# Routing-weight stage: first trip of the row-building and product loops taken out of the loop, waits regrouped

A Trainium2 kernel in raw Bass, reviewed for correctness before it was run.

## The reference

~~~python
import math
import jax, jax.numpy as jnp
from jax import lax
import numpy as np
D_MODEL = 1024
BATCH = 1
SEQ = 512
DEPTH = 1
DEC_BATCH = 8
DEC_SEQ = 1
PAST_LEN = 1024
PAGE_SIZE = 128
N_HEADS = 8
HEAD_DIM = 64
N_KV_HEADS = 2
ATT_WIDTH = N_HEADS * HEAD_DIM
IDX_HEADS = 8
IDX_DIM = 64
TOPK_MAX = 256
Q_BLOCK = 128
N_BUCKETS = 32
MAX_EXACT = N_BUCKETS // 2
MAX_DISTANCE = 128
HG_HEADS = 4
HG_DK = 128
HG_DV = 128
HG_KEY_WIDTH = HG_HEADS * HG_DK
HG_VAL_WIDTH = HG_HEADS * HG_DV
HG_CHUNK = 64
PEER_HEADS = 8
PEER_NKEYS = 128
PEER_EXPERTS = PEER_NKEYS * PEER_NKEYS
PEER_DQ = 256
PEER_TOPK = 16
PEER_BLOCK = 256
PLE_DIM = 256
EPS = 1e-6
IN_SPLITS = (ATT_WIDTH, N_KV_HEADS * HEAD_DIM, N_KV_HEADS * HEAD_DIM,
             IDX_HEADS * IDX_DIM, IDX_DIM, IDX_HEADS,
             HG_KEY_WIDTH, HG_KEY_WIDTH, HG_VAL_WIDTH, HG_VAL_WIDTH,
             D_MODEL, D_MODEL)
IN_WIDTH = sum(IN_SPLITS)
kernel_name = 'dsa_hgrn2_peer_hybrid_step'
def rmsnorm(x, g):
    xf = x.astype(jnp.float32)
    y = xf * lax.rsqrt(jnp.mean(xf * xf, axis=-1, keepdims=True) + EPS)
    return (y * g.astype(jnp.float32)).astype(x.dtype)
def rel_bucket(dist):
    n = jnp.maximum(dist, 0)
    nf = jnp.maximum(n, 1).astype(jnp.float32)
    large = MAX_EXACT + (jnp.log(nf / MAX_EXACT) / math.log(MAX_DISTANCE / MAX_EXACT)
                         * (N_BUCKETS - MAX_EXACT)).astype(jnp.int32)
    large = jnp.minimum(large, N_BUCKETS - 1)
    return jnp.where(n < MAX_EXACT, n, large)
rows_gather = jax.vmap(lambda a, i: a[i])
def index_topk(qi, wi, ki, qpos, topk):
    s = jnp.einsum('bqhd,bld->bqhl', qi.astype(jnp.float32), ki.astype(jnp.float32)) * IDX_DIM ** -0.5
    score = jnp.einsum('bqh,bqhl->bql', wi.astype(jnp.float32), jax.nn.relu(s))
    causal = jnp.arange(ki.shape[1], dtype=jnp.int32)[None, :] <= qpos[:, None]
    score = jnp.where(causal[None], score, -jnp.inf)
    _, idx = lax.top_k(score, topk)
    valid = idx <= qpos[None, :, None]
    return idx, valid
def sparse_attend(q, kg, vg, idx, valid, qpos, rel_bias):
    B, Q = q.shape[:2]
    G = N_HEADS // N_KV_HEADS
    qg = q.reshape(B, Q, N_KV_HEADS, G, HEAD_DIM).astype(jnp.float32)
    logits = jnp.einsum('bqcgd,bqncd->bqcgn', qg, kg.astype(jnp.float32)) * HEAD_DIM ** -0.5
    bucket = rel_bucket(qpos[None, :, None] - idx)
    bias = rel_bias.astype(jnp.float32)[bucket]
    bias = bias.reshape(B, Q, -1, N_KV_HEADS, G).transpose(0, 1, 3, 4, 2)
    logits = jnp.where(valid[:, :, None, None, :], logits + bias, -jnp.inf)
    p = jax.nn.softmax(logits, axis=-1)
    o = jnp.einsum('bqcgn,bqncd->bqcgd', p, vg.astype(jnp.float32))
    return o.reshape(B, Q, ATT_WIDTH).astype(q.dtype)
def attn_prompt(q, k, v, qi, ki, wi, rel_bias):
    B, T = q.shape[:2]
    topk = min(TOPK_MAX, T // 4)
    nb = T // Q_BLOCK
    def blk(a):
        return a.reshape((B, nb, Q_BLOCK) + a.shape[2:]).swapaxes(0, 1)
    qpos = jnp.arange(T, dtype=jnp.int32).reshape(nb, Q_BLOCK)
    def one(args):
        qb, qib, wib, pos = args
        idx, valid = index_topk(qib, wib, ki, pos, topk)
        kg = rows_gather(k, idx)
        vg = rows_gather(v, idx)
        return sparse_attend(qb, kg, vg, idx, valid, pos, rel_bias)
    out = lax.map(one, (blk(q), blk(qi), blk(wi), qpos))
    return out.swapaxes(0, 1).reshape(B, T, ATT_WIDTH)
def attn_sample(q, k_new, v_new, qi, ki_new, wi, cache_k, cache_v, cache_kidx, page_table, rel_bias):
    DB, T = q.shape[:2]
    past = page_table.shape[1] * PAGE_SIZE
    topk = min(TOPK_MAX, (past + T) // 4)
    ki_past = cache_kidx[page_table].reshape(DB, past, IDX_DIM)
    ki_all = jnp.concatenate([ki_past.astype(ki_new.dtype), ki_new], axis=1)
    qpos = past + jnp.arange(T, dtype=jnp.int32)
    idx, valid = index_topk(qi, wi, ki_all, qpos, topk)
    is_past = (idx < past)[..., None, None]
    pidx = jnp.minimum(idx, past - 1)
    phys = rows_gather(page_table, pidx // PAGE_SIZE)
    off = pidx % PAGE_SIZE
    nidx = jnp.clip(idx - past, 0, T - 1)
    kg = jnp.where(is_past, cache_k[phys, off].astype(k_new.dtype), rows_gather(k_new, nidx))
    vg = jnp.where(is_past, cache_v[phys, off].astype(v_new.dtype), rows_gather(v_new, nidx))
    return sparse_attend(q, kg, vg, idx, valid, qpos, rel_bias)
def hgrn2_scan(q, k, v, logf, S0, chunk):
    B, T, H, DK = q.shape
    DV = v.shape[-1]
    n = T // chunk
    def blk(a):
        return a.reshape((B, n, chunk) + a.shape[2:]).swapaxes(0, 1)
    tri = jnp.tril(jnp.ones((chunk, chunk), dtype=bool))
    def step(S, args):
        qc, kc, vc, lf = args
        b = jnp.cumsum(lf, axis=1)
        rel = b[:, :, None] - b[:, None, :]
        decay = jnp.exp(jnp.where(tri[None, :, :, None, None], rel, -jnp.inf))
        A = jnp.einsum('bthd,btshd,bshd->bhts', qc, decay, kc)
        o = (jnp.einsum('bhts,bshv->bthv', A, vc)
             + jnp.einsum('bthd,bhdv->bthv', qc * jnp.exp(b), S))
        bl = b[:, -1]
        S = (jnp.exp(bl)[..., None] * S
             + jnp.einsum('bshd,bshv->bhdv', kc * jnp.exp(bl[:, None] - b), vc))
        return S, o
    S, o = lax.scan(step, S0, (blk(q), blk(k), blk(v), blk(logf)))
    return o.swapaxes(0, 1).reshape(B, T, H, DV), S
def hgrn2_branch(hq, hf, hi, hg, lb, g_hgrn, S0):
    B, T = hq.shape[:2]
    f32 = jnp.float32
    lbh = lb.reshape(HG_HEADS, HG_DK)
    q = hq.reshape(B, T, HG_HEADS, HG_DK).astype(f32)
    f = lbh + (1.0 - lbh) * jax.nn.sigmoid(hf.reshape(B, T, HG_HEADS, HG_DK).astype(f32))
    v = hi.reshape(B, T, HG_HEADS, HG_DV).astype(f32)
    chunk = math.gcd(T, HG_CHUNK)
    o, S = hgrn2_scan(q, 1.0 - f, v, jnp.log(f), S0, chunk)
    o = rmsnorm(o, g_hgrn).reshape(B, T, HG_VAL_WIDTH)
    return (o * jax.nn.silu(hg.astype(f32))).astype(hq.dtype), S
def peer(x, wq, subkeys, u, v):
    N = x.shape[0]
    pad = (-N) % PEER_BLOCK
    xp = jnp.pad(x, ((0, pad), (0, 0))).reshape(-1, PEER_BLOCK, D_MODEL)
    f32 = jnp.float32
    def one(xb):
        qh = (xb @ wq).reshape(PEER_BLOCK, PEER_HEADS, 2, PEER_DQ // 2).astype(f32)
        s1 = jnp.einsum('nhd,kd->nhk', qh[:, :, 0], subkeys[0].astype(f32))
        s2 = jnp.einsum('nhd,kd->nhk', qh[:, :, 1], subkeys[1].astype(f32))
        v1, i1 = lax.top_k(s1, PEER_TOPK)
        v2, i2 = lax.top_k(s2, PEER_TOPK)
        cand = (v1[..., :, None] + v2[..., None, :]).reshape(PEER_BLOCK, PEER_HEADS, PEER_TOPK * PEER_TOPK)
        sc, ci = lax.top_k(cand, PEER_TOPK)
        e = (jnp.take_along_axis(i1, ci // PEER_TOPK, axis=-1) * PEER_NKEYS
             + jnp.take_along_axis(i2, ci % PEER_TOPK, axis=-1))
        g = jax.nn.softmax(sc, axis=-1)
        ue = u[e]
        ve = v[e]
        a = jax.nn.gelu(jnp.einsum('nd,nhkd->nhk', xb, ue, preferred_element_type=f32), approximate=False)
        return jnp.einsum('nhk,nhkd->nd', (g * a).astype(x.dtype), ve).astype(x.dtype)
    return lax.map(one, xp).reshape(-1, D_MODEL)[:N]
def decoder_layer(x, p, S0, attn_fn, lb, g_mix, w_in, w_branch_a, w_branch_b, w_out, g_hgrn,
                  g_ffn, peer_wq, peer_subkeys, peer_u, peer_v, g_ple, w_ple_gate, w_ple_proj):
    B, T, _ = x.shape
    h = rmsnorm(x, g_mix)
    offs = np.cumsum(IN_SPLITS)[:-1].tolist()
    aq, ak, av, iq, ik, iw, hq, hf, hi, hg, za, zb = jnp.split(h @ w_in, offs, axis=-1)
    q = aq.reshape(B, T, N_HEADS, HEAD_DIM)
    k = ak.reshape(B, T, N_KV_HEADS, HEAD_DIM)
    v = av.reshape(B, T, N_KV_HEADS, HEAD_DIM)
    qi = iq.reshape(B, T, IDX_HEADS, IDX_DIM)
    wi = iw * IDX_HEADS ** -0.5
    att = attn_fn(q, k, v, qi, ik, wi)
    hgo, S = hgrn2_branch(hq, hf, hi, hg, lb, g_hgrn, S0)
    mix = jax.nn.sigmoid(za) * (att @ w_branch_a) + jax.nn.sigmoid(zb) * (hgo @ w_branch_b)
    x = x + mix @ w_out
    x = x + peer(rmsnorm(x, g_ffn).reshape(B * T, D_MODEL), peer_wq, peer_subkeys, peer_u, peer_v).reshape(B, T, D_MODEL)
    x = x + jax.nn.sigmoid(rmsnorm(x, g_ple) @ w_ple_gate) * (p @ w_ple_proj)
    return x, k, v, ik, S
def setup_inputs(seed: int = 0) -> dict:
    key = jax.random.key(seed)
    ks = jax.random.split(key, 32)
    f32 = jnp.float32
    n_pages = PAST_LEN // PAGE_SIZE
    n_used = DEC_BATCH * n_pages
    n_phys = n_used + max(1, n_used // 4)
    def nrm(k, shape, scale=1.0):
        return jax.random.normal(k, shape, f32) * scale
    def gain(k, shape):
        return 1.0 + 0.1 * jax.random.normal(k, shape, f32)
    page_table = jax.random.permutation(ks[0], n_phys)[:n_used].reshape(DEC_BATCH, n_pages).astype(jnp.int32)
    return {
        'x_prompt': nrm(ks[1], (BATCH, SEQ, D_MODEL)),
        'x_sample': nrm(ks[2], (DEC_BATCH, DEC_SEQ, D_MODEL)),
        'cache_k': nrm(ks[3], (DEPTH, n_phys, PAGE_SIZE, N_KV_HEADS, HEAD_DIM)),
        'cache_v': nrm(ks[4], (DEPTH, n_phys, PAGE_SIZE, N_KV_HEADS, HEAD_DIM)),
        'cache_kidx': nrm(ks[5], (DEPTH, n_phys, PAGE_SIZE, IDX_DIM)),
        'state_hgrn': nrm(ks[6], (DEPTH, DEC_BATCH, HG_HEADS, HG_DK, HG_DV), 0.5),
        'page_table': page_table,
        'p_prompt': nrm(ks[7], (DEPTH, BATCH, SEQ, PLE_DIM)),
        'p_sample': nrm(ks[8], (DEPTH, DEC_BATCH, DEC_SEQ, PLE_DIM)),
        'g_mix': gain(ks[9], (DEPTH, D_MODEL)),
        'w_in': nrm(ks[10], (DEPTH, D_MODEL, IN_WIDTH), D_MODEL ** -0.5),
        'w_branch_a': nrm(ks[11], (DEPTH, ATT_WIDTH, D_MODEL), ATT_WIDTH ** -0.5),
        'w_branch_b': nrm(ks[12], (DEPTH, HG_VAL_WIDTH, D_MODEL), HG_VAL_WIDTH ** -0.5),
        'w_out': nrm(ks[13], (DEPTH, D_MODEL, D_MODEL), D_MODEL ** -0.5),
        'g_hgrn': gain(ks[14], (DEPTH, HG_DV)),
        'lb_logits': nrm(ks[15], (DEPTH + 1, HG_KEY_WIDTH), 0.5),
        'rel_bias': nrm(ks[16], (N_BUCKETS, N_HEADS), 0.5),
        'g_ffn': gain(ks[17], (DEPTH, D_MODEL)),
        'peer_wq': nrm(ks[18], (DEPTH, D_MODEL, PEER_HEADS * PEER_DQ), D_MODEL ** -0.5),
        'peer_subkeys': nrm(ks[19], (DEPTH, 2, PEER_NKEYS, PEER_DQ // 2), (PEER_DQ // 2) ** -0.5),
        'peer_u': nrm(ks[20], (DEPTH, PEER_EXPERTS, D_MODEL), D_MODEL ** -0.5),
        'peer_v': nrm(ks[21], (DEPTH, PEER_EXPERTS, D_MODEL), PEER_HEADS ** -0.5),
        'g_ple': gain(ks[22], (DEPTH, D_MODEL)),
        'w_ple_gate': nrm(ks[23], (DEPTH, D_MODEL, D_MODEL), D_MODEL ** -0.5),
        'w_ple_proj': nrm(ks[24], (DEPTH, PLE_DIM, D_MODEL), PLE_DIM ** -0.5),
        'g_final': gain(ks[25], (D_MODEL,)),
    }
def reference(x_prompt, x_sample, cache_k, cache_v, cache_kidx, state_hgrn, page_table, p_prompt, p_sample,
              g_mix, w_in, w_branch_a, w_branch_b, w_out, g_hgrn, lb_logits, rel_bias, g_ffn,
              peer_wq, peer_subkeys, peer_u, peer_v, g_ple, w_ple_gate, w_ple_proj, g_final):
    lb_all = jnp.cumsum(jax.nn.softmax(lb_logits.astype(jnp.float32), axis=0), axis=0)
    xp, xs = x_prompt, x_sample
    kp_l, vp_l, kip_l, sp_l = [], [], [], []
    ks_l, vs_l, kis_l, ss_l = [], [], [], []
    for i in range(DEPTH):
        lw = (g_mix[i], w_in[i], w_branch_a[i], w_branch_b[i], w_out[i], g_hgrn[i], g_ffn[i],
              peer_wq[i], peer_subkeys[i], peer_u[i], peer_v[i], g_ple[i], w_ple_gate[i], w_ple_proj[i])
        attn_p = lambda q, k, v, qi, ki, wi: attn_prompt(q, k, v, qi, ki, wi, rel_bias)
        attn_s = lambda q, k, v, qi, ki, wi: attn_sample(q, k, v, qi, ki, wi, cache_k[i], cache_v[i],
                                                         cache_kidx[i], page_table, rel_bias)
        S0p = jnp.zeros((xp.shape[0], HG_HEADS, HG_DK, HG_DV), jnp.float32)
        xp, kp, vp, kip, Sp = decoder_layer(xp, p_prompt[i], S0p, attn_p, lb_all[i], *lw)
        xs, kss, vss, kis, Ss = decoder_layer(xs, p_sample[i], state_hgrn[i].astype(jnp.float32), attn_s, lb_all[i], *lw)
        kp_l.append(kp); vp_l.append(vp); kip_l.append(kip); sp_l.append(Sp.astype(state_hgrn.dtype))
        ks_l.append(kss); vs_l.append(vss); kis_l.append(kis); ss_l.append(Ss.astype(state_hgrn.dtype))
    y_prompt = rmsnorm(xp, g_final)
    y_sample = rmsnorm(xs, g_final)
    return (y_prompt, y_sample, jnp.stack(kp_l), jnp.stack(vp_l), jnp.stack(kip_l), jnp.stack(sp_l),
            jnp.stack(ks_l), jnp.stack(vs_l), jnp.stack(kis_l), jnp.stack(ss_l))
_drawn_inputs = setup_inputs
def setup_inputs(seed=0):
    import zlib
    import numpy as np
    out = dict(_drawn_inputs(seed))
    spreads = {}
    factors = {'g_ple': 3.216}
    for name, (base, spread) in spreads.items():
        noise = np.random.default_rng([zlib.crc32(name.encode()), seed]).standard_normal(out[name].shape)
        drawn = base * np.exp(spread * noise) if base else spread * noise
        out[name] = __import__('jax').numpy.asarray(drawn.astype(out[name].dtype))
    for name, factor in factors.items():
        out[name] = (out[name] * factor).astype(out[name].dtype)
    return out
~~~

## The kernel before

This version passed the check below.

Parts that the change does not touch are left out, as marked.

~~~python
from contextlib import ExitStack
import math
import numpy as np
import concourse.bass as bass
from concourse import mybir
F32 = mybir.dt.float32
U32 = mybir.dt.uint32
I32 = mybir.dt.int32
ALU = mybir.AluOpType
ACT = mybir.ActivationFunctionType
X = mybir.AxisListType.X
P = 128
D = 1024
DC = D // P
TP = 512
NT = TP // P
TS = 8
N = TP + TS
HALF = N // 2
HD = 64
NH = 8
NQ = NH * HD // P
HG = 4
CH = 32
NCH = TP // CH
PAST = 1024
PG = 128
NPG = PAST // PG
L = PAST + 1
TOPP = min(256, TP // 4)
TOPS = min(256, L // 4)
SK = TP + P
REV = PAST + P
NB = 32
PH = 8
PK = 16
SLOT = PH * PK
E1 = 128
SENT = -3.0e38
LOW = -1.0e38
OFF = -1.0e30
EPS = 1e-6
AQ, AK, IQ, HQ, HGT, HF, ZA, ZB, MT = 0, 4, 5, 9, 13, 17, 21, 29, 37
TB = 130
NBLK = N // TB
def halves(ap):
    return ap.rearrange("p (j n) -> p j n", j=2)
class Alloc:
    def __init__(self, nc, ctx):
        self.nc, self.ctx = nc, ctx
    def sb(self, name, shape, dt=F32):
        return self.ctx.enter_context(self.nc.sbuf_tensor(name, shape, dt))
    def ps(self, name, shape):
        return self.ctx.enter_context(self.nc.psum_tensor(name, shape, F32))
    def sem(self, name):
        return self.nc.alloc_semaphore(name)
# ... lines 57 to 96 left out
def constants(nc, a, I, c):
    s_c, s_c2, s_d = a.sem("const_made"), a.sem("bias_row_set"), a.sem("const_loaded")
    with nc.Block() as block:
        @block.gpsimd
        def _(pool):
# ... lines 102 to 131 left out
            link(nc.gpsimd.affine_select(out=c.selT[:, :], in_=c.selT[:, :], compare_op=ALU.is_ge, fill=0.0,
                                         base=NH - 1, pattern=[[NH, TS]], channel_multiplier=-1))
            link(nc.gpsimd.iota(c.iota[:, :], pattern=[[1, P]], base=0, channel_multiplier=0,
                                allow_small_or_imprecise_dtypes=True))
        @block.sync
        def _(sp):
# ... lines 138 to 146 left out
def project(nc, I, O, c, h, proj, ikT, vtok, hitok, iwtok):
    RING = 4
    with ExitStack() as ctx:
# ... lines 150 to 161 left out
        TT = NT + 1
        @block.sync
        def _(sp):
# ... lines 165 to 167 left out
            sp.dma_start(wik[:, :, :], I["w_ik"]).then_inc(s_wi, 16)
            with sp.Fori(1, MT // RING) as i:
                for r in range(RING):
                    sp.wait_ge(s_pp, (i - 1) * RING + r + 1)
# ... lines 172 to 183 left out
        def _(pe):
# ... lines 185 to 203 left out
            for r in range(RING):
                tile(r, 16, max(0, r - 1))
            with pe.Fori(1, MT // RING) as i:
                for r in range(RING):
                    tile(r, i * 16 + 16, i * RING + r - 1)
# ... lines 209 to 217 left out
        def _(dve):
            for t in range(TT):
# ... lines 220 to 223 left out
                nc.vector.tensor_copy(hitok[0:m, t, 196:512], pt[0:m, t % 2, 1, 0:316])
                nc.vector.tensor_scalar(iwtok[0:m, t, :], pt[0:m, t % 2, 1, 316:324], NH ** -0.5, None,
                                        ALU.mult).then_inc(s_ct, 1)
            dve.wait_ge(s_ik, 1)
# ... lines 228 to 230 left out
        def _(act):
            def evacuate(m, r, func):
                act.wait_ge(s_pp, m + 1)
                nc.scalar.activation(halves(proj[:, m, :]), pp[:, r, :, 0:HALF], func).then_inc(s_cp, 1)
            with act.Fori(0, (HF - 1) // 2) as i:
                for r in range(2):
                    evacuate(i * 2 + r, r, ACT.Identity)
            evacuate(HF - 1, 0, ACT.Identity)
            with act.Fori(0, (MT - HF) // 2) as i:
                for r in range(2):
                    evacuate(i * 2 + HF + r, (HF + r) % 2, ACT.Sigmoid)
def index_prompt(nc, c, proj, ikT, iwtok, maskp):
    with ExitStack() as ctx:
# ... lines 244 to 248 left out
        m8 = a.sb("ix_max8", [P, 8])
        s_ps, s_rl, s_ac, s_v = (a.sem("ix_" + x) for x in ("product", "relu", "accumulated", "chain"))
        block = ctx.enter_context(nc.Block())
        @block.tensor
        def _(pe):
            n = 0
            for t in range(1, NT):
                S = (t + 1) * P
                for h in range(NH):
# ... lines 258 to 260 left out
                    nc.tensor.matmul(ps[:, n % 4, 0:S], proj[r:r + HD, IQ + h // 2, t * P:(t + 1) * P],
                                     ikT[r:r + HD, 0:S], start=True, stop=True).then_inc(s_ps, 1)
                    n += 1
        @block.scalar
        def _(act):
            n = 0
            for t in range(1, NT):
                S = (t + 1) * P
# ... lines 269 to 276 left out
        def _(dve):
# ... lines 278 to 280 left out
            for t in range(1, NT):
                S = (t + 1) * P
                for h in range(NH):
                    dve.wait_ge(s_rl, n + 1)
                    if h == 0:
                        ins = nc.vector.tensor_scalar(sc[:, 0, 0:S], rl[:, n % 4, 0:S], iwtok[:, t, 0:1], None,
                                                      ALU.mult)
                    else:
# ... lines 289 to 302 left out
def bias_table(nc, c, onehot, rev, scratch, toep):
    with ExitStack() as ctx:
# ... lines 305 to 307 left out
        s_h = a.sem("bias_onehot_loaded")
        s_p, s_c, s_o, s_i = (a.sem("bias_" + x) for x in ("product", "copied", "stored", "loaded"))
        block = ctx.enter_context(nc.Block())
        W = REV // 3
        @block.tensor
        def _(pe):
            pe.wait_ge(s_h, 16)
            for j in range(3):
                last = nc.tensor.matmul(pb[0:NH, j, 0:W], c.rb[:, :], oh[:, j * W:(j + 1) * W],
                                        start=True, stop=True)
            last.then_inc(s_p, 1)
        @block.vector
        def _(dve):
            dve.wait_ge(s_p, 1)
            nc.vector.tensor_copy(rev[:, :].rearrange("h (j w) -> h j w", j=3), pb[0:NH, :, 0:W]).then_inc(s_c, 1)
        @block.sync
        def _(sp):
# ... lines 325 to 328 left out
            sp.wait_ge(s_o, 16)
            src = bass.AP(tensor=scratch.tensor, offset=P - 1, ap=[[SK - 1, P], [P * SK, NH], [1, TP]])
            sp.dma_start(toep[:, :, :], src).then_inc(s_i, 16)
            sp.wait_ge(s_i, 16)
def attend_prompt(nc, c, proj, vtok, maskp, toep, attT):
    with ExitStack() as ctx:
# ... lines 335 to 347 left out
        at = a.sb("at_att", [P, 2, 512])
        s_l, s_b, s_m, s_n, s_e, s_x, s_c, s_o, s_r, s_a, s_t, s_f = (a.sem("at_" + x) for x in (
            "product", "biased", "masked", "negmax_made", "exp", "turned", "turn_copied", "pv", "recip_made",
            "normalised", "att_turned", "att_copied"))
        block = ctx.enter_context(nc.Block())
        work = [(t, m, g) for t in range(NT) for m in range(4) for g in range(2)]
        @block.tensor
        def _(pe):
            def logits(n):
                t, m, g = work[n]
                S = (t + 1) * P
                if n >= 2:
                    pe.wait_ge(s_b, n - 1)
                nc.tensor.matmul(pl[:, n % 2, 0:S], proj[HD * g:HD * g + HD, AQ + m, t * P:S],
                                 proj[HD * g:HD * g + HD, AK, 0:S], start=True, stop=True).then_inc(s_l, 1)
            def turn(n):
                t, m, g = work[n]
# ... lines 365 to 398 left out
        def _(dve):
            def score(n):
                t, m, g = work[n]
                S = (t + 1) * P
# ... lines 403 to 405 left out
                nc.vector.scalar_tensor_tensor(out=lg[:, n % 2, 0:S], in0=pl[:, n % 2, 0:S], scalar=HD ** -0.5,
                                               in1=toep[:, h, u:TP], op0=ALU.mult, op1=ALU.add).then_inc(s_b, 1)
                dve.wait_ge(s_b, n + 1)
                if n >= 2:
                    dve.wait_ge(s_e, n - 1)
# ... lines 411 to 413 left out
                dve.wait_ge(s_m, n + 1)
                nc.vector.tensor_scalar(nm[:, t, h:h + 1], mx[:, t, h:h + 1], -1.0, None, ALU.mult).then_inc(s_n, 1)
            def turned(n):
                t, m, g = work[n]
                S = (t + 1) * P
# ... lines 419 to 443 left out
        def _(act):
            for n, (t, m, g) in enumerate(work):
                S = (t + 1) * P
# ... lines 447 to 452 left out
def sample_attention(nc, I, c, proj, ikT, vtok, iwtok, rev, attT):
    R = TS * NH
    with ExitStack() as ctx:
# ... lines 456 to 487 left out
        def load(eng, src, dst, b, s):
            for g in range(NPG):
                page = eng.value_load(c.small["pages"][0:1, b * NPG + g:b * NPG + g + 1], min_val=0, max_val=79)
                eng.dma_start(dst[:, g, :], src[bass.ds(page, 1), :, :].rearrange("a p n -> p (a n)")).then_inc(s, 16)
        @block.sync
        def _(sp):
# ... lines 494 to 520 left out
        def _(dve):
# ... lines 522 to 527 left out
            for m in range(4):
                for g in range(2):
                    h = m + 4 * g
                    d = qa[:, :, :, :].rearrange("p a b h -> p (a b h)")[HD * g:HD * g + HD, h:h + 72 * 7 + 1:72]
                    nc.vector.tensor_scalar(d, proj[HD * g:HD * g + HD, AQ + m, TP:N], HD ** -0.5, None,
                                            ALU.mult).then_inc(s_q, 1)
            dve.wait_ge(s_wT, 1)
# ... lines 535 to 542 left out
            link(nc.vector.tensor_reduce(mx[:, 0:1], pSf[0:R, 0:L], X, ALU.max))
            nc.vector.tensor_scalar(mx[:, 1:2], mx[:, 0:1], -1.0, None, ALU.mult).then_inc(s_nm, 1)
            dve.wait_ge(s_e, 1)
            link(nc.vector.reciprocal(mx[:, 3:4], mx[:, 2:3]))
            link(nc.vector.tensor_scalar(pr[:, :], pr[:, :], mx[:, 3:4], None, ALU.mult))
            link(nc.vector.tensor_scalar(pn[:, :], c.selT[:, :], pr[:, PAST:L], None, ALU.mult))
            dve.wait_ge(s_tn, 1)
            nc.vector.tensor_copy(pT[:, :, :], pX[:, 0, :].rearrange("p (g r) -> p g r", r=R)).then_inc(s_tc, 1)
# ... lines 551 to 559 left out
        def _(pe):
# ... lines 561 to 574 left out
            for s0, s1 in pieces:
                last = nc.tensor.matmul(pCf[0:TS, s0:s1], wb[:, :], rl[:, s0:s1], start=True, stop=True)
            last.then_inc(s_sc, 1)
            for b in range(TS):
# ... lines 579 to 586 left out
            for s0, s1 in pieces:
                nc.tensor.matmul(pSf[0:R, s0:s1], c.sel_h[:, :, :].rearrange("p a b -> p (a b)"), rev[:, s0:s1],
                                 start=False, stop=False)
                last = nc.tensor.matmul(pSf[0:R, s0:s1], c.sel_b[:, :, :].rearrange("p a b -> p (a b)"), mk[:, s0:s1],
                                        start=False, stop=True)
            last.then_inc(s_pk, 1)
            pe.wait_ge(s_v, 2 * (TOPS // 8) + 4)
# ... lines 594 to 597 left out
            pe.wait_ge(s_tc, 2)
            nc.tensor.matmul(pO[:, 0, 0:R], vtok[0:TS, NT, :], pnT[:, :], start=True, stop=False,
                             skip_group_check=True)
            for b in range(TS):
                pe.wait_ge(s_vl[b % 4], 16 * NPG * (b // 4 + 1))
                for g in range(NPG):
                    last = nc.tensor.matmul(pO[:, 0, b * NH:(b + 1) * NH], vc[:, b % 4, g, :],
                                            pT[:, g, b * NH:(b + 1) * NH], start=False,
                                            stop=(b == TS - 1 and g == NPG - 1), skip_group_check=True)
                last.then_inc(s_ov, 1)
def hgrn(nc, I, O, c, proj, hitok, hgoT):
    M = CH // 2 - 1
    RS = 2 * (P // CH) + 1
    with ExitStack() as ctx:
# ... lines 612 to 622 left out
        AT = a.sb("hg_scores", [P, 2, HG, P])
# ... lines 624 to 631 left out
        s_v, s_a, s_d, s_o = a.sem("hg_dve_chain"), a.sem("hg_act"), a.sem("hg_loaded"), a.sem("hg_stored")
        s_lb, s_f, s_b, s_d1, s_d2, s_w = (a.sem("hg_" + x) for x in (
            "lbdiff", "f_made", "b_made", "mid_diff", "end_diff", "weighted"))
        s_x, s_xc, s_s, s_sc, s_u, s_st, s_oo, s_oc = (a.sem("hg_" + x) for x in (
# ... lines 636 to 641 left out
        with nc.Block() as block:
# ... lines 643 to 662 left out
            def _(dve):
# ... lines 664 to 679 left out
                for h in range(HG):
                    dve.wait_ge(s_a, 2 + h)
                    nc.vector.tensor_tensor_scan(bb[:, h, :], c.reset[:, :], dd[:, h, 0:TP], 0.0, ALU.mult,
                                                 ALU.add).then_inc(s_b, 1)
                for h in range(HG):
                    dve.wait_ge(s_b, h + 1)
                    b = chunks(bb, h)
                    nc.vector.tensor_tensor(chunks(dd, h), b, b[:, :, M:M + 1].to_broadcast([P, NCH, CH]),
# ... lines 688 to 703 left out
        with nc.Block() as block:
            @block.tensor
            def _(pe):
# ... lines 707 to 714 left out
                def kv_of(n):
# ... lines 716 to 718 left out
                    for h in range(HG):
                        last = nc.tensor.matmul(pB[:, n % 2, h * P:(h + 1) * P], k2T[r:r + CH, h, t, :],
                                                hitok[r:r + CH, t, h * P:(h + 1) * P], start=True, stop=True)
                    last.then_inc(s_u, 1)
                def scores(t):
                    if t >= 2:
                        pe.wait_ge(s_sc, t - 1)
                    for h in range(HG):
                        last = nc.tensor.matmul(pA[:, t % 2, h * P:(h + 1) * P], k1[:, h, t * P:(t + 1) * P],
                                                q1[:, h, t * P:(t + 1) * P], start=True, stop=True)
                    last.then_inc(s_s, 1)
                def out(t):
# ... lines 731 to 734 left out
                    for h in range(HG):
                        o = pO[:, t % 2, h * P:(h + 1) * P]
                        nc.tensor.matmul(o, hitok[:, t, h * P:(h + 1) * P], AT[:, t % 2, h, :],
                                         start=True, stop=False, skip_group_check=True)
                        for j in range(P // CH):
                            n = t * (P // CH) + j
                            last = nc.tensor.matmul(o[:, j * CH:(j + 1) * CH], st[:, n % RS, h, :],
                                                    q2[:, h, n * CH:(n + 1) * CH], start=False,
                                                    stop=(j == P // CH - 1), skip_group_check=True)
                    last.then_inc(s_oo, 1)
                for t in range(NT):
# ... lines 746 to 749 left out
                for b in range(TS):
                    if b >= 2:
                        pe.wait_ge(s_vc, b - 1)
                    nc.tensor.matmul(pO[:, 2 + b % 2, :], c.pick[:, b, :], hitok[0:TS, NT, :],
                                     start=True, stop=True).then_inc(s_vb, 1)
                pe.wait_ge(s_ss, TS)
                pe.wait_ge(s_st, NCH * HG)
                for b in range(TS):
                    for h in range(HG):
                        last = nc.tensor.matmul(pB[:, 0, h * TS + b:h * TS + b + 1], ss[:, b, h, :],
                                                proj[:, HQ + h, TP + b:TP + b + 1], start=True, stop=True)
                last.then_inc(s_so, 1)
            @block.vector
            def _(dve):
# ... lines 764 to 791 left out
                for b in range(TS):
# ... lines 793 to 795 left out
                    for h in range(HG):
                        ins = nc.vector.tensor_scalar(kv[:, b % 2, h, :], pO[:, 2 + b % 2, h * P:(h + 1) * P],
                                                      kk[:, h, TP + b:TP + b + 1], None, ALU.mult)
                    ins.then_inc(s_vc, 1)
                    dve.wait_ge(s_vc, b + 1)
# ... lines 801 to 817 left out
        with nc.Block() as block:
# ... lines 819 to 829 left out
            def _(pe):
                for h in range(HG):
# ... lines 832 to 834 left out
                    for j in range(2):
                        last = nc.tensor.matmul(pO[:, 2 * (h % 2) + j, 0:HALF], c.ones[:, :],
                                                sq[:, h, j * HALF:(j + 1) * HALF], start=True, stop=True)
                    last.then_inc(s_ms, 1)
            @block.vector
# ... lines 840 to 851 left out
def merge(nc, I, c, proj, attT, hgoT, x):
    RING = 4
    with ExitStack() as ctx:
# ... lines 855 to 861 left out
        s_w = [a.sem(f"mg_loaded{r}") for r in range(RING)]
        s_p, s_g, s_m, s_o, s_x = (a.sem("mg_" + k) for k in ("products", "gated", "mixed", "out_product", "added"))
        block = ctx.enter_context(nc.Block())
        @block.sync
        def _(sp):
            for n in range(2 * DC):
                if n >= RING:
                    k = n - RING
                    sp.wait_ge(s_p if k < DC else s_o, k % DC + 1)
                src = I["w_ab"][n] if n < DC else I["w_out"][n - DC]
                sp.dma_start(ring[:, n % RING], src).then_inc(s_w[n % RING], 16)
        @block.tensor
        def _(pe):
            for n in range(2 * DC):
                pe.wait_ge(s_w[n % RING], 16 * (n // RING + 1))
                m = n % DC
                if n < DC:
                    if n >= 2:
                        pe.wait_ge(s_g, 2 * (n - 1))
                    for ps, src, k0 in ((pa, attT, 0), (pb, hgoT, 4)):
                        for j in range(2):
                            for k in range(4):
                                last = nc.tensor.matmul(ps[:, n % 2, j, 0:HALF], ring[:, n % RING, k0 + k, :],
                                                        src[:, k, j * HALF:(j + 1) * HALF],
                                                        start=(k == 0), stop=(k == 3))
                    last.then_inc(s_p, 1)
                else:
                    if m == 0:
# ... lines 890 to 899 left out
        def _(dve):
            for m in range(DC):
                dve.wait_ge(s_p, m + 1)
                if m >= 2:
                    dve.wait_ge(s_m, m - 1)
# ... lines 905 to 915 left out
def route(nc, I, c, xn, i1T, i2T, gT):
    RING = 4
    NG = 2 * PH
    TT = NT + 1
    with ExitStack() as ctx:
# ... lines 921 to 925 left out
        s_w = [a.sem(f"rt_loaded{r}") for r in range(RING)]
        s_k, s_p, s_c = a.sem("rt_keys_loaded"), a.sem("rt_product"), a.sem("rt_copied")
        with nc.Block() as block:
            @block.sync
            def _(sp):
                sp.dma_start(sk[:, :, :], I["subkeys"]).then_inc(s_k, 16)
                for n in range(NG):
                    if n >= RING:
                        sp.wait_ge(s_p, n - RING + 1)
                    sp.dma_start(ring[:, n % RING], I["w_q"][n]).then_inc(s_w[n % RING], 16)
            @block.tensor
            def _(pe):
                pe.wait_ge(s_k, 16)
                for n in range(NG):
# ... lines 940 to 942 left out
                    for j in range(2):
                        for k in range(DC):
                            last = nc.tensor.matmul(pq[:, n % 2, j, 0:HALF], ring[:, n % RING, k, :],
                                                    xn[:, k, j * HALF:(j + 1) * HALF],
                                                    start=(k == 0), stop=(k == DC - 1))
                    last.then_inc(s_p, 1)
            @block.scalar
            def _(act):
                for n in range(NG):
                    act.wait_ge(s_p, n + 1)
                    nc.scalar.activation(halves(q[:, n, :]), pq[:, n % 2, :, 0:HALF], ACT.Identity).then_inc(s_c, 1)
                act.wait_ge(s_c, NG)
        S = a.sb("rt_scores", [P, 2, NG, P])
# ... lines 956 to 973 left out
        with nc.Block() as block:
            @block.tensor
            def _(pe):
                def scores(t):
# ... lines 978 to 980 left out
                    for g in range(NG):
                        last = nc.tensor.matmul(ps[0:m, g // 4, (g % 4) * P:(g % 4 + 1) * P], q[:, g, t * P:t * P + m],
                                                sk[:, g % 2, :], start=True, stop=True)
                    last.then_inc(s_s, 1)
                def turn(t):
# ... lines 986 to 995 left out
                    turn(t)
            @block.scalar
            def _(act):
                for t in range(TT):
                    m = P if t < NT else TS
                    act.wait_ge(s_s, t + 1)
                    if t >= 2:
                        act.wait_ge(s_t, t - 1)
                    nc.scalar.copy(S[0:m, t % 2].rearrange("p g k -> p (g k)"),
                                   ps[0:m, :, :].rearrange("p a b -> p (a b)")).then_inc(s_sc, 1)
                    act.wait_ge(s_e, t + 1)
                    nc.scalar.activation(ex[0:m, :, :], se[0:m, 2], ACT.Exp).then_inc(s_ex, 1)
            @block.vector
            def _(dve):
                link = Chain(dve, s_v)
                for t in range(TT):
                    m = P if t < NT else TS
                    dve.wait_ge(s_sc, t + 1)
                    for g in range(NG):
                        s = S[0:m, t % 2, g, :]
                        w = wk[0:m, g % 2, :]
                        link(nc.vector.max(v[0:m, g, 0:8], s))
                        link(nc.vector.max_index(ix[0:m, g, 0:8], v[0:m, g, 0:8], s))
                        link(nc.vector.match_replace(w, v[0:m, g, 0:8], s, SENT))
                        link(nc.vector.max(v[0:m, g, 8:16], w))
                        link(nc.vector.max_index(ix[0:m, g, 8:16], v[0:m, g, 8:16], w))
                    vv = v[0:m].rearrange("p (h a) k -> p h a k", a=2)
                    link(nc.vector.tensor_tensor(cd[0:m], vv[:, :, 0, :].unsqueeze(3).to_broadcast([m, PH, PK, PK]),
                                                 vv[:, :, 1, :].unsqueeze(2).to_broadcast([m, PH, PK, PK]), ALU.add))
                    for h in range(PH):
                        s = cd[0:m, h].rearrange("p a b -> p (a b)")
                        w = cw[0:m, :]
                        link(nc.vector.max(sv[0:m, h, 0:8], s))
                        link(nc.vector.max_index(ci[0:m, h, 0:8], sv[0:m, h, 0:8], s))
                        link(nc.vector.match_replace(w, sv[0:m, h, 0:8], s, SENT))
                        link(nc.vector.max(sv[0:m, h, 8:16], w))
                        link(nc.vector.max_index(ci[0:m, h, 8:16], sv[0:m, h, 8:16], w))
                    if t >= 1:
                        dve.wait_ge(s_x, t)
                    nc.vector.tensor_tensor(se[0:m, 2], sv[0:m], sv[0:m, :, 0:1].to_broadcast([m, PH, PK]),
                                            ALU.subtract).then_inc(s_e, 1)
                    link(nc.vector.tensor_scalar(cb[0:m, 0], ci[0:m], 4, None, ALU.logical_shift_right))
                    link(nc.vector.tensor_scalar(cb[0:m, 1], ci[0:m], PK - 1, None, ALU.bitwise_and))
                    link(nc.vector.tensor_copy(cf[0:m], cb[0:m]))
                    link(nc.vector.tensor_copy(ixf[0:m], ix[0:m]))
                    iv = ixf[0:m].rearrange("p (h a) k -> p h a k", a=2)
                    o3 = oh[0:m]
                    o4 = oh[0:m].rearrange("p (h s) k -> p h s k", h=PH)
                    for j in range(2):
                        part = cf[0:m, j].rearrange("p h k -> p (h k)").unsqueeze(2).to_broadcast([m, SLOT, PK])
                        link(nc.vector.tensor_tensor(o3, part, c.iota[0:m, 0:PK].unsqueeze(1).to_broadcast(
                            [m, SLOT, PK]), ALU.is_equal))
                        link(nc.vector.tensor_tensor(o4, o4, iv[:, :, j, :].unsqueeze(2).to_broadcast(
                            [m, PH, PK, PK]), ALU.mult))
                        link(nc.vector.tensor_reduce(se[0:m, j].rearrange("p h k -> p (h k)"), o3, X, ALU.add))
                    dve.wait_ge(s_ex, t + 1)
                    link(nc.vector.tensor_reduce(sm[0:m, 0, :], ex[0:m], X, ALU.add))
                    link(nc.vector.reciprocal(sm[0:m, 1, :], sm[0:m, 0, :]))
                    nc.vector.tensor_tensor(se[0:m, 2], ex[0:m], sm[0:m, 1, :].unsqueeze(2).to_broadcast(
                        [m, PH, PK]), ALU.mult).then_inc(s_t, 1)
                    dve.wait_ge(s_x, t + 1)
                    for j, dst in enumerate((i1T, i2T, gT)):
                        link(nc.vector.tensor_copy(dst[:, t * P:t * P + m], px[:, 0, j * P:j * P + m]))
def routing_weights(nc, c, i1T, i2T, gT, W):
    G = 2
    with ExitStack() as ctx:
        a = Alloc(nc, ctx)
        B = a.sb("rw_b", [P, G, P])
        A = a.sb("rw_a", [P, G, P])
        out = a.sb("rw_out", [P, P, TB])
        ps = a.ps("rw_ps", [P, 2, 512])
        s_b, s_p, s_c, s_o = (a.sem("rw_" + k) for k in ("rows_made", "product", "copied", "stored"))
        block = ctx.enter_context(nc.Block())
        @block.vector
        def _(dve):
            with dve.Fori(0, N // G) as i:
                for g in range(G):
                    dve.wait_ge(s_p, i * G)
                    n = bass.ds(i * G + g, 1)
                    nc.vector.tensor_scalar(B[:, g, :], c.iota[:, :], i2T[:, n], None, ALU.is_equal)
                    nc.vector.tensor_scalar(A[:, g, :], c.iota[:, :], i1T[:, n], gT[:, n], ALU.is_equal,
                                            ALU.mult).then_inc(s_b, 1)
        @block.tensor
        def _(pe):
            with pe.Fori(0, N // G) as i:
                pe.wait_ge(s_c, i * G)
                for g in range(G):
                    pe.wait_ge(s_b, i * G + g + 1)
                    nc.tensor.matmul(ps[:, g, 0:P], B[:, g, :], A[:, g, :], start=True, stop=True).then_inc(s_p, 1)
        @block.scalar
        def _(act):
            for b in range(NBLK):
                if b >= 1:
                    act.wait_ge(s_o, 16 * b)
                with act.Fori(0, TB // G) as i:
                    for g in range(G):
                        act.wait_ge(s_p, i * G + b * TB + g + 1)
                        nc.scalar.copy(out[:, :, bass.ds(i * G + g, 1)], ps[:, g, 0:P].unsqueeze(2)).then_inc(s_c, 1)
        @block.sync
        def _(sp):
            for b in range(NBLK):
                sp.wait_ge(s_c, (b + 1) * TB)
                sp.dma_start(W[:, :, b * TB:(b + 1) * TB].rearrange("i p n -> p i n"), out[:, :, :]).then_inc(s_o, 16)
            sp.wait_ge(s_o, 16 * NBLK)
def experts(nc, I, xn, W, x):
    E = 8
    NG = E1 // E
    UR, VR = 4, 8
    with ExitStack() as ctx:
        a = Alloc(nc, ctx)
        u = a.sb("ex_u", [P, UR, DC, P])
        v = a.sb("ex_v", [P, E, D])
        w = a.sb("ex_w", [P, UR, N])
        ge = a.sb("ex_gelu", [P, 2, N])
        H = a.sb("ex_h", [P, 2, E, N])
        pu = a.ps("ex_ps_u", [P, 2, 2, 512])
        pv = a.ps("ex_ps_v", [P, 2, 2, 512])
        s_u = [a.sem(f"ex_u_loaded{r}") for r in range(UR)]
        s_w = [a.sem(f"ex_w_loaded{r}") for r in range(UR)]
        s_v = a.sem("ex_v_loaded")
        s_pu, s_ge, s_h, s_pv, s_ac = (a.sem("ex_" + k) for k in (
            "u_product", "gelu", "hidden", "v_product", "added"))
        block = ctx.enter_context(nc.Block())
        def sum_at(base, k):
            return k if isinstance(base, int) and base == 0 else base + k
        @block.sync
        def _(sp):
            def loads(i0, e, first):
                r = e % UR
                if not first:
                    sp.wait_ge(s_pu, i0 + (e - UR + 1))
                sp.dma_start(u[:, r], I["uT"][i0 + e]).then_inc(s_u[r], 16)
            for e in range(UR):
                loads(0, e, True)
            for e in range(UR, E):
                loads(0, e, False)
            with sp.Fori(1, NG) as g:
                for e in range(E):
                    loads(g * E, e, False)
        @block.gpsimd
        def _(pool):
            def loads(i0, e, first):
                r = e % UR
                if not first:
                    pool.wait_ge(s_h, i0 + (e - UR + 1))
                pool.dma_start(w[:, r, :], W[i0 + e, :, :] if isinstance(i0, int) else
                               W[bass.ds(i0 + e, 1), :, :].rearrange("a p n -> p (a n)")).then_inc(s_w[r], 16)
            for e in range(UR):
                loads(0, e, True)
            for e in range(UR, E):
                loads(0, e, False)
            with pool.Fori(1, NG) as g:
                for e in range(E):
                    loads(g * E, e, False)
        @block.scalar
        def _(act):
            vsrc = I["v"].rearrange("(g e p) d -> g p e d", p=P, e=E)
            act.dma_start(v[:, :, :], vsrc[0]).then_inc(s_v, 16)
            def gelus(i0, e, free):
                act.wait_ge(s_pu, i0 + e + 1)
                if free is not None:
                    act.wait_ge(s_h, free)
                nc.scalar.activation(halves(ge[:, e % 2, :]), pu[:, e % 2, :, 0:HALF], ACT.Gelu).then_inc(s_ge, 1)
            for e in range(E):
                gelus(0, e, e - 1 if e >= 2 else None)
            with act.Fori(1, NG) as g:
                for e in range(E):
                    gelus(g * E, e, g * E + (e - 1))
                act.wait_ge(s_pv, g * DC)
                act.dma_start(v[:, :, :], vsrc[bass.ds(g, 1)].rearrange("g p e d -> p (g e) d")).then_inc(s_v, 16)
        @block.vector
        def _(dve):
            def hide(i0, e, b, free):
                dve.wait_ge(s_ge, i0 + e + 1)
                dve.wait_ge(s_w[e % UR], (i0 // UR if isinstance(i0, int) else i0 // UR) * 16 + (e // UR + 1) * 16)
                if free is not None:
                    dve.wait_ge(s_pv, free)
                nc.vector.tensor_tensor(H[:, b, e, :], ge[:, e % 2, :], w[:, e % UR, :], ALU.mult).then_inc(s_h, 1)
# ... lines 1174 to 1181 left out
            for e in range(E):
                hide(0, e, 0, None)
            for e in range(E):
                hide(E, e, 1, None)
            for m in range(DC):
                add(0, m)
            with dve.Fori(1, NG // 2) as q:
                for b in range(2):
                    for e in range(E):
# ... lines 1191 to 1197 left out
        def _(pe):
            def first(i0, e, wait):
                r = e % UR
                pe.wait_ge(s_u[r], i0 * (16 // UR) + (e // UR + 1) * 16)
                if wait is not None:
                    pe.wait_ge(s_ge, wait)
                for j in range(2):
# ... lines 1205 to 1223 left out
            for e in range(E):
                first(0, e, e - 1 if e >= 2 else None)
            for e in range(E):
                first(E, e, E + e - 1)
            second(0, 0)
            with pe.Fori(1, NG // 2) as q:
                for b in range(2):
                    for e in range(E):
# ... lines 1232 to 1234 left out
def per_layer_input(nc, I, c, xn, x):
    RING = 4
    PC = 2
    with ExitStack() as ctx:
# ... lines 1239 to 1245 left out
        s_w = [a.sem(f"pl_loaded{r}") for r in range(RING)]
        s_i, s_p, s_s, s_g, s_x = (a.sem("pl_" + k) for k in ("p_loaded", "products", "sigmoid", "gated", "added"))
        block = ctx.enter_context(nc.Block())
        @block.sync
        def _(sp):
            sp.dma_start(pT[:, :, :], I["pT"]).then_inc(s_i, 16)
            for n in range(DC):
                if n >= RING:
                    sp.wait_ge(s_p, n - RING + 1)
                sp.dma_start(ring[:, n % RING], I["w_gp"][n]).then_inc(s_w[n % RING], 16)
        @block.tensor
        def _(pe):
            pe.wait_ge(s_i, 16)
            for n in range(DC):
# ... lines 1260 to 1262 left out
                for ps, src, k0, kn in ((pa, xn, 0, DC), (pb, pT, DC, PC)):
                    for j in range(2):
                        for k in range(kn):
                            last = nc.tensor.matmul(ps[:, n % 2, j, 0:HALF], ring[:, n % RING, k0 + k, :],
                                                    src[:, k, j * HALF:(j + 1) * HALF],
                                                    start=(k == 0), stop=(k == kn - 1))
                last.then_inc(s_p, 1)
        @block.scalar
        def _(act):
            for n in range(DC):
                act.wait_ge(s_p, n + 1)
                if n >= 2:
                    act.wait_ge(s_g, n - 1)
# ... lines 1276 to 1296 left out
def build(nc, I, O, scratch):
    with ExitStack() as ctx:
        a = Alloc(nc, ctx)
        c = Tiles()
        c.ones, c.ident, c.causal, c.tri, c.iota = (a.sb(k, [P, P]) for k in ("ones", "ident", "causal", "tri", "iota"))
        c.reset = a.sb("reset", [P, TP])
        c.sel_b, c.sel_h = a.sb("sel_b", [TS, TS, NH]), a.sb("sel_h", [TS, TS, NH])
# ... lines 1304 to 1339 left out
        with ExitStack() as mid:
            b = Alloc(nc, mid)
            i1T, i2T, gT = (b.sb(k, [P, N]) for k in ("i1T", "i2T", "gT"))
            route(nc, I, c, h, i1T, i2T, gT)
            routing_weights(nc, c, i1T, i2T, gT, scratch["W"])
        experts(nc, I, h, scratch["W"], x)
        rms_block(nc, 2, rms_sems, x, h, c.small["g_ple"], c.ones, c.eps)
# ... lines 1347 to 1359 left out
def kernel(**inputs):
# ... lines 1361 to 1402 left out
    for name, arr in arrays.items():
        arr = np.ascontiguousarray(arr)
        sent["in_" + name] = arr
        I[name] = nc.dram_tensor("in_" + name, arr.shape, mybir.dt.from_np(arr.dtype), kind="ExternalInput").ap()
    shapes = {"yT": [P, DC, N], "kT": [P, N], "v_p": [TP, P], "v_s": [TS, P], "ikT": [HD, N],
              "hg_p": [P, HG, P], "hg_s": [P, TS, HG, P]}
    O = {k: nc.dram_tensor("out_" + k, s, F32, kind="ExternalOutput").ap() for k, s in shapes.items()}
    scratch = {"rev": nc.dram_tensor("scratch_rev", [NH, P, SK], F32).ap(),
               "W": nc.dram_tensor("scratch_w", [E1, P, N], F32).ap()}
# ... lines 1412 to 1416 left out
    kidx = got["ikT"].T
    return (y[None, :TP], y[TP:, None],
            k[None, None, :TP], got["v_p"].reshape(1, 1, TP, 2, HD), kidx[None, None, :TP],
            got["hg_p"].transpose(1, 0, 2)[None, None],
            k[TP:][None, :, None], got["v_s"].reshape(1, TS, 1, 2, HD), kidx[TP:][None, :, None],
            got["hg_s"].transpose(1, 2, 0, 3)[None])
~~~

## The change

The routing-weight stage turns each token's 128 selected expert slots into a dense weight map: two one-hot row sets made on VectorE, one 128x128 product per token on TensorE, a copy by ScalarE into a staging tile, and a store per 130 tokens. The change issues the first pair of tokens as straight-line code, so that the loops start at trip 1 and no wait asks for a count of zero. VectorE now waits once per pair instead of once per token. The constants in the wait thresholds are folded before being added to the loop variable, so each trip has less register arithmetic.

~~~diff
--- before.py
+++ after.py
@@ -1067,30 +1067,37 @@
         s_b, s_p, s_c, s_o = (a.sem("rw_" + k) for k in ("rows_made", "product", "copied", "stored"))
         block = ctx.enter_context(nc.Block())
         @block.vector
         def _(dve):
-            with dve.Fori(0, N // G) as i:
+            def rows(n, g):
+                nc.vector.tensor_scalar(B[:, g, :], c.iota[:, :], i2T[:, n], None, ALU.is_equal)
+                nc.vector.tensor_scalar(A[:, g, :], c.iota[:, :], i1T[:, n], gT[:, n], ALU.is_equal,
+                                        ALU.mult).then_inc(s_b, 1)
+            for g in range(G):
+                rows(slice(g, g + 1), g)
+            with dve.Fori(1, N // G) as i:
+                dve.wait_ge(s_p, i * G)
                 for g in range(G):
-                    dve.wait_ge(s_p, i * G)
-                    n = bass.ds(i * G + g, 1)
-                    nc.vector.tensor_scalar(B[:, g, :], c.iota[:, :], i2T[:, n], None, ALU.is_equal)
-                    nc.vector.tensor_scalar(A[:, g, :], c.iota[:, :], i1T[:, n], gT[:, n], ALU.is_equal,
-                                            ALU.mult).then_inc(s_b, 1)
+                    rows(bass.ds(i * G + g, 1), g)
         @block.tensor
         def _(pe):
-            with pe.Fori(0, N // G) as i:
+            def product(made, g):
+                pe.wait_ge(s_b, made)
+                nc.tensor.matmul(ps[:, g, 0:P], B[:, g, :], A[:, g, :], start=True, stop=True).then_inc(s_p, 1)
+            for g in range(G):
+                product(g + 1, g)
+            with pe.Fori(1, N // G) as i:
                 pe.wait_ge(s_c, i * G)
                 for g in range(G):
-                    pe.wait_ge(s_b, i * G + g + 1)
-                    nc.tensor.matmul(ps[:, g, 0:P], B[:, g, :], A[:, g, :], start=True, stop=True).then_inc(s_p, 1)
+                    product(i * G + (g + 1), g)
         @block.scalar
         def _(act):
             for b in range(NBLK):
                 if b >= 1:
                     act.wait_ge(s_o, 16 * b)
                 with act.Fori(0, TB // G) as i:
                     for g in range(G):
-                        act.wait_ge(s_p, i * G + b * TB + g + 1)
+                        act.wait_ge(s_p, i * G + (b * TB + g + 1))
                         nc.scalar.copy(out[:, :, bass.ds(i * G + g, 1)], ps[:, g, 0:P].unsqueeze(2)).then_inc(s_c, 1)
         @block.sync
         def _(sp):
             for b in range(NBLK):
~~~

## The check

The check is the build for the chip, then a run in the instruction-level simulator with its race detector on. The run must end, and the outputs must be finite and agree with the reference within bounds. The ways it can end:

A. it passes
B. a data race: two accesses to the same memory (SBUF, PSUM or DRAM) that nothing orders, a PSUM bank conflict among them
C. a semaphore race: a wait that different increments can meet, or an increment or clear that is not ordered with a wait and can change what the wait sees
D. deadlock or hang: instructions wait on each other for ever, whether the build finds the cycle, the simulator stops, or the run times out
E. NaN or inf turns up in an output or on the way
F. wrong values: finite, but they differ from the reference by more than the check allows
G. a read of memory that was never written or still holds another tile's data, or an access out of bounds
H. the build refuses the kernel: no space, an operand or instruction that the hardware rules do not allow, or a check of the builder such as low-precision accumulation
I. the chip stops the program with an error

## The review, before the run

Numbers used: `N` = 520, `G` = 2, so `N // G` = 260 pairs; `TB` = 130, `NBLK` = 4, `TB // G` = 65.

**`B` and `A` (VectorE writes, TensorE reads).** This is the riskiest place, because one of two waits was removed. In trip i, `dve.wait_ge(s_p, i * G)` now stands once, before both calls of `rows`. The removed wait had the same threshold. At s_p >= 2i, both products of pair i-1 are done, so both slots 0 and 1 are free. Trip 1 waits for 2, which are the two peeled products. The peeled rows write slots that no one has read in this stage, where the old wait asked for 0 and ordered nothing.

**Rows to product.** `s_b` rises once per token, on the `A` instruction that follows `B` on the same in-order engine, as before. The peeled products wait for 1 and 2. Trip i waits for 2i+1 and 2i+2 through `product(i * G + (g + 1), g)`. Total increments are 2 + 259*2 = 520, and the last threshold is 259*2+2 = 520.

**PSUM `ps`.** The shape `[P, 2, 512]` in fp32 gives each `g` a bank of its own. TensorE rewrites the banks in trip i only after `pe.wait_ge(s_c, i * G)`, when ScalarE has copied out both tokens of pair i-1. The peeled products need no such wait, since their banks have no earlier reader in this block. Every product has `start=True, stop=True`, so nothing accumulates on old contents.

**ScalarE copies.** The threshold `i * G + (b * TB + g + 1)` is the same number as before. Block b, trip i, slot g waits for 130b+2i+g+1, one more than the token's index. The largest is 390+128+2 = 520, which equals the products issued: 2 + 518.

**Staging tile `out`.** ScalarE writes it and the sync queue stores it. `act.wait_ge(s_o, 16 * b)` stops block b until store b-1 has landed, and `sp.wait_ge(s_c, (b + 1) * TB)` holds the store until 130 more copies are complete. Only one store is in flight, so partial DMA counts cannot mix. These lines are unchanged.

**Deadlock.** Rows of pair i need products of pair i-1. Products of pair i need rows i and copies i-1. Copies i need products i. The chain always points to an earlier item. At a block boundary ScalarE waits for a store that needs only copies already issued. The peeled head runs with no outside wait, so the chain starts.

**Semaphore races.** `s_b`, `s_p`, `s_c` and `s_o` each have one incrementing engine or queue, and none is cleared in the stage.

**Indices and operands.** `rows(slice(g, g + 1), g)` gives `i2T[:, 0:1]` and `i2T[:, 1:2]`, which are `[P, 1]` fp32 scalars. The loop covers columns 2 to 519 with `bass.ds(i * G + g, 1)`. No column is skipped or repeated. `n` and `g` are arguments, so there is no late-binding trouble in the helpers.

**Build.** `Fori(1, ...)` with waits on its variable already appears in `project` and `experts`. Static `[P, 1]` scalars appear in `index_prompt`. No tile, semaphore or bank is added.

**Producer of `i1T`, `i2T`, `gT`.** They come from the chained copies in `route`, in an earlier block. The peeled reads touch the same columns that trip 0 touched before, at the same place in VectorE's stream.

**Numerics.** The operations, operands and order per token are the same, so the values should not change.

The place that deserves least trust is the single VectorE wait that now covers both slots. It holds because its threshold counts both products of the previous pair.

Chances: A 96%, B 1%, C 0.5%, D 0.5%, E 0.2%, F 0.5%, G 0.3%, H 0.8%, I 0.2%.

Forecast: A

## The result

The version passed the check.

## Which parts matter

Each of these was run through the same check:

- the change without its part at lines 1071 to 1084 (from `with dve.Fori(0, N // G) as i:`) of the kernel before: passed the check
- the change without its part at lines 1092 to 1092 (from `act.wait_ge(s_p, i * G + b * TB + g + 1)`) of the kernel before: passed the check

## Why

The result is a pass, and both partial runs passed too. The stage keeps its old handshake: each product, copy and store has its old threshold, apart from the waits for 0 that are gone. VectorE still asks for `i * G` products before it builds pair i.

**Row slots `B` and `A`.** VectorE writes them and TensorE reads them. One `dve.wait_ge(s_p, i * G)` per trip replaces two waits with the same threshold. At trip 1 the threshold is 2, which only the two straight-line products can supply. At trip 259 it is 518, reached when pair 258 is finished. Both slots of the previous pair have therefore been read before either is rewritten. A threshold of `(i - 1) * G` would have let VectorE overwrite rows that TensorE might still be reading. A threshold of `(i + 1) * G` would have stopped the stage. In code order the VectorE wait comes first and the rows of pair i follow it, while in TensorE's stream `pe.wait_ge(s_b, made)` stands before the products of pair i. VectorE would wait for those products and TensorE for those rows. Neither slip was run.

**Row counts.** `s_b` rises once per token: 2 outside the loop and 259 × 2 inside, 520 in all. The products wait for 1 and 2, then for `i * G + (g + 1)`, which ends at 259 × 2 + 2 = 520. VectorE and TensorE both start their loops at trip 1 after the same two tokens. Had VectorE alone kept `Fori(0, N // G)` after the straight-line pair, it would have made tokens 0 and 1 twice, and trip 0 would have rewritten the slots behind a wait for 0. From there the two engines would disagree on which token a count means. That was not run.

**PSUM `ps`.** Each `g` owns 512 fp32 values, one bank. TensorE rewrites a bank in trip i after `pe.wait_ge(s_c, i * G)`, when both copies of pair i-1 are complete. Within a trip, ScalarE may read one bank while TensorE writes the other. `start=True, stop=True` makes each product independent of the bank's old contents. The first two products have no copy to wait for; the old trip 0 waited for 0, which ordered nothing.

**ScalarE thresholds.** `i * G + (b * TB + g + 1)` groups the same sum differently. The largest is 64 × 2 + 390 + 1 + 1 = 520, equal to the products issued. `TB` is even, so no pair straddles two of the four blocks of 130. The tile `out` is still protected by `act.wait_ge(s_o, 16 * b)` and `sp.wait_ge(s_c, (b + 1) * TB)`, both unchanged.

**What the runs decide.** Leaving out the ScalarE part keeps the peeled head and the single wait, and it passed. The restructured VectorE and TensorE code therefore passes without the regrouped sum. Leaving out the other part keeps the old loops beside the regrouped sum, and it passed as well. The two parts do not depend on each other.

**What is not settled.** No timing is shown, so whether the stage became faster is open. No run weakens or removes a wait that the new version still has, so the runs show that its waits suffice under this check, not that each is needed. The first use of `B`, `A` and `ps` rests on the boundary with the preceding block in both versions, and no run tests that boundary by itself.

## On a chip

By the code, `s_b` is raised only by the second of the two VectorE instructions that make a token's rows, so on a chip the product also relies on the `B` write having landed when the `A` write completes. The Trainium skill's VectorE page says the drain between two VectorE instructions is not a data-visibility fence, and it measures stale reads between neighbouring VectorE instructions rather than this case; nothing shown runs it on a chip. The version before the change has the same dependence.

## The review in hindsight

The forecast was right. The deciding step was to compare the removed wait with the one that stayed: "The removed wait had the same threshold." Putting in trip 1 then showed that 2 is exactly the count of the straight-line products. The totals for `s_b` and `s_p`, each ending at 520, closed the off-by-one suspicion, and the chain of rows, products and copies closed the deadlock one.

One gap is real but small. For `ps` the review says "their banks have no earlier reader in this block", and for the rows that no one has read the slots "in this stage". It does not say what orders the first writes after an earlier stage that may have used the same memory. The old trip 0 waited for 0, so it had no more protection than the straight-line head; saying so for `ps`, as was said for the rows, would have closed the point by comparison.

## What to carry to other kernels

When the first trip is taken out of a loop shared by several engines, check that on every engine the straight-line code and the loop together cover each token once, and that straight-line plus looped increments reach the largest threshold waited for. When several waits in a trip become one, compare thresholds: here the two waits asked for the same number, and that number already covered both slots. A wait for zero orders nothing, so dropping it is safe only to the extent that the first use was already safe.
